# A change to a kernel

A Trainium2 kernel in raw Bass. Each change is traced through the code before it is run; then its result is given, and at the end why.

## The inputs

From the reference program:

~~~python
D_MODEL = 1024
BATCH = 1
SEQ = 256
DEPTH = 2
N_A_LAYERS = DEPTH // 2
N_B_LAYERS = DEPTH - N_A_LAYERS
M_HEADS = 4
M_DV = D_MODEL // M_HEADS
M_DK = M_DV // 2
M_CHUNK = 64
GATE_CAP = 15.0
M_QK_W = M_HEADS * M_DK
M_V_W = M_HEADS * M_DV
M_IN_COLS = 2 * M_QK_W + 2 * M_V_W + 2 * M_HEADS
M_SPLITS = [M_QK_W, 2 * M_QK_W, 2 * M_QK_W + M_V_W, 2 * M_QK_W + 2 * M_V_W, 2 * M_QK_W + 2 * M_V_W + M_HEADS]
A_HEAD_DIM = 64
A_Q_HEADS = D_MODEL // A_HEAD_DIM
A_KV_HEADS = 4
A_GROUP = A_Q_HEADS // A_KV_HEADS
WINDOW = 128
ROPE_DIM = A_HEAD_DIM // 4
ROPE_THETA = 500000.0
D_FF = 4 * D_MODEL
PLE_DIM = 256
LN_EPS = 1e-5
DEEPNORM_ALPHA = (2 * DEPTH) ** 0.25
DEEPNORM_BETA = (8 * DEPTH) ** -0.25
DEPTH_2 = 1
HEAD_DIM = 64
N_HEADS_NSA = 8
N_KV_NSA = 2
GROUP_NSA = N_HEADS_NSA // N_KV_NSA
N_HEADS_FOX = 8
MIX_WIDTH = (N_HEADS_NSA + N_HEADS_FOX) * HEAD_DIM
NSA_Q_W = N_HEADS_NSA * HEAD_DIM
NSA_KV_W = N_KV_NSA * HEAD_DIM
FOX_W = N_HEADS_FOX * HEAD_DIM
D_PLE = 256
def setup_inputs(seed=0):
    out = dict(first_inputs(seed))
    for name, value in second_inputs(seed + 1).items():
        if name != "x":
            out[name + "_2"] = value
    return out
def setup_inputs(seed=0):
    import zlib
    import numpy as np
    out = dict(_drawn_inputs(seed))
    spreads = {}
    factors = {'a_b_igate': 58.458,
     'a_head_norm_g': 8.0,
     'kv_b': 4.555,
     'b_b_q': 8.0,
     'b_sinks': 8.0,
     'ple_b_gate': 8.0,
     'ffn1_norm_2': 2.808,
     'q_norm_nsa_2': 4.938,
     'k_norm_cmp_2': 30.547,
     'k_norm_slc_2': 8.0,
     'k_norm_win_2': 8.0,
     'cmp_pos_k_2': 8.0,
     'cmp_pos_v_2': 25.809,
     'q_norm_fox_2': 4.44,
     'k_norm_fox_2': 3.766,
     'ffn2_norm_2': 4.224,
     'ple_gate_norm_2': 28.662,
     'ple_norm_2': 12.147,
     'out_norm_nsa_2': 3.624,
     'out_norm_fox_2': 3.8}
    for name, (base, spread) in spreads.items():
        noise = np.random.default_rng([zlib.crc32(name.encode()), seed]).standard_normal(out[name].shape)
        drawn = base * np.exp(spread * noise) if base else spread * noise
        out[name] = jnp.asarray(drawn.astype(out[name].dtype))
    for name, factor in factors.items():
        out[name] = (out[name] * factor).astype(out[name].dtype)
    return out
~~~

## The kernel

This version passes the check below. Parts that the changes do not touch are left out, as marked.

~~~python
import math
from contextlib import ExitStack
import numpy as np
import concourse.bass as bass
from concourse import mybir
F32 = mybir.dt.float32
F32R = mybir.dt.float32r
BF16 = mybir.dt.bfloat16
I32 = mybir.dt.int32
ALU = mybir.AluOpType
ACT = mybir.ActivationFunctionType
AX = mybir.AxisListType
P = 128
SEQ = 256
TT = SEQ // P
D = 1024
KT = D // P
BANK = 512
# ... lines 19 to 24 left out
M_HEADS, M_DK, M_DV, GATE_CAP = 4, 128, 256, 15.0
HD = 64
# ... lines 27 to 31 left out
N_Q, N_KV, FOX = 8, 2, 8
VSL, VWN, GA, VF, FL, VW = 0, 128, 256, 280, 792, 800
CMP_BLOCK, CMP_STRIDE, CMP_HID = 32, 16, 256
N_CMP = (SEQ - CMP_BLOCK) // CMP_STRIDE + 1
# ... lines 36 to 41 left out
        self.sem, self.total = sem, 0
class Chain:
    def __init__(self, eng, steps):
        self.eng, self.steps = eng, steps
    def do(self, ins):
        self.steps.total += 1
        ins.then_inc(self.steps.sem, 1)
        self.eng.wait_ge(self.steps.sem, self.steps.total)
# ... lines 50 to 115 left out
    half = lambda i: slice(4 * i, 4 * i + 4)
# ... lines 117 to 127 left out
    half = lambda i: slice(4 * i, 4 * i + 4)
# ... lines 129 to 145 left out
    slot_of, after, last, usual = [], [], None, []
# ... lines 147 to 167 left out
    out, at = [], 0
    if isinstance(K.loads[n], Joined):
        whole = joined(slot, K.loads[n][0].shape[1], sum(p.shape[2] for p in K.loads[n]))
        for src in K.loads[n]:
# ... lines 172 to 174 left out
    for src in K.loads[n]:
# ... lines 176 to 184 left out
        for dst, src in zip(pieces_in(K, n, K.ring[:, n % SLOTS, :]), K.loads[n]):
# ... lines 186 to 208 left out
        lo, hi = half_of(load_size(K, n), j)
# ... lines 210 to 219 left out
        lo, hi = half_of(load_size(K, n), j)
# ... lines 221 to 226 left out
def weights_here(K, pe, n, half=1):
# ... lines 228 to 238 left out
    return K.nc.tensor.matmul(out, x[1], w[0], start=False, stop=stop)
# ... lines 240 to 259 left out
        mm = product_low(K, out, xs(k), [x[:, k, :, :] for x in w], half == 1 and k == KT // 2 - 1)
# ... lines 261 to 265 left out
    for half in range(2):
        w = [joined(x, KT // 2, BANK) for x in parts_of(K, first + half)]
        tiles = [(k, half * KT // 2 + k, j) for k in range(KT // 2) for j in range(2)]
        cols = lambda j: slice((2 * q + j) * P, (2 * q + j + 1) * P)
# ... lines 270 to 285 left out
    cols = slice(q * P, (q + 1) * P)
    for half in range(2):
        w = [x.rearrange("p (g k n) -> p k g n", g=2, k=KT // 2) for x in parts_of(K, first + half)]
        weights_here(K, pe, first + half)
        tiles = [(k, half * KT // 2 + k, g) for k in range(KT // 2) for g in range(2)]
# ... lines 291 to 300 left out
def feed_forward(K, count, width, gated, tail, embedding=False, rows={}):
# ... lines 302 to 308 left out
    total = count * (2 + nd)
# ... lines 310 to 650 left out
class Tail:
    def __init__(self, K, kind, ready, order, gain=None, shift=None, step=None, column=None, lead=None, ready_x=False,
                 by_rstd=False):
        self.by_rstd = by_rstd
        self.ready_x, self.order = ready_x, order
        self.K, self.kind, self.ready, self.lead = K, kind, ready, lead
        self.gain, self.shift, self.step, self.column = gain, shift, step, column
        self.scaled = column is not None
        self.marks, self.row_loads = {}, list(K.row_loads)
        self.region, K.region = K.region, None
# ... lines 661 to 675 left out
        K.led = lead is not None
    def rows(self, eng, t, h):
        if self.kind == "layer" or self.step is not None:
            eng.wait_ge(self.K.rows_ready.sem, self.rows0 + 2 * t + h + 1)
        else:
            self.ready(eng, t, h)
# ... lines 682 to 687 left out
        K, nc = self.K, self.K.nc
# ... lines 689 to 754 left out
        K, nc = self.K, self.K.nc
# ... lines 756 to 777 left out
        K, nc = self.K, self.K.nc
# ... lines 779 to 801 left out
        K, nc = self.K, self.K.nc
# ... lines 803 to 817 left out
    def tiles(self, h):
        n = KT // 2
        return [(h * n + k, 1) for k in range(n)] if self.scaled else [(h * n, n)]
    def bank(self, t, h, first, n):
        at = first - h * KT // 2
        return self.K.psum[:, 4 + 2 * t + h, at * P:(at + n) * P].rearrange("p (k n) -> p k n", k=n)
    def scale(self, first):
        return self.K.cols[:, self.column + first:self.column + first + 1] if self.scaled else 1.0
# ... lines 826 to 1232 left out
def rotate_both(K, ch, x, table=1, done=None):
    nc = K.nc
    n = x.shape[2]
    at = table * TT * HALF
# ... lines 1237 to 1256 left out
            4: [(K.uqf[:, t, 512:1024], 0, 512)],
            5: [(K.uv2[:, t, VF:FL], 0, 512)]}[c]
# ... lines 1259 to 1265 stand in the diff
        self.ac0, self.vc0 = K.act_turned.total, K.dve_turned.total
        self.va0, self.og0, self.za0 = K.values_ready.total, K.group_out.total, K.z_added.total
        K.z_added.total += sum(x["add"] for x in groups)
        same = lambda i: [j for j in range(i) if banks[j] == banks[i]]
        self.prior = [same(i)[-1] if same(i) else None for i in range(self.n)]
        self.filled = [u["fill"] is not None and p is not None for u, p in zip(units, self.prior)]
        self.mw0 = K.mask_written.total
        K.mask_written.total += sum(self.filled)
        for signal in (K.scores_ready, K.masked_scores, K.probs_ready, K.probs_turned, K.values_ready):
            signal.total += self.n
# ... lines 1276 to 1282 stand in the diff
        return [(s, min(P, u["size"] - s)) for s in range(0, u["size"], P)]
    def copied(self, eng, i):
        if self.by_act[i]:
            eng.wait_ge(self.K.act_turned.sem, self.ac0 + sum(self.by_act[:i + 1]))
        else:
            eng.wait_ge(self.K.dve_turned.sem, self.vc0 + i + 1 - sum(self.by_act[:i + 1]))
    def pair(self, i):
        return self.K.psum[:, self.banks[i], :].rearrange("p (a n) -> p a n", a=2)[:, :, 0:self.units[i]["size"]]
    def joint_scores(self, pe, i):
        K, nc, n = self.K, self.K.nc, 2 * N_CMP
        pe.wait_ge(K.probs_ready.sem, self.pr0 + self.prior[i] + 1)
# ... lines 1294 to 1298 left out
        nc.tensor.matmul(K.psum[:, self.banks[i], 0:4 * n], K.ident16[:, :], mask, start=False, stop=True,
                         skip_group_check=True).then_inc(K.scores_ready.sem, 4)
    def joint_maximum(self, dve, ch, i):
        K, nc, n = self.K, self.K.nc, 8 * N_CMP
        by_head = lambda x: x.rearrange("p (h n) -> p h n", n=N_CMP)
        dve.wait_ge(K.scores_ready.sem, self.sc0 + i + 4)
        scores, top = by_head(K.psum[:, self.banks[i], 0:n]), K.neg_max[:, 2 * i:2 * i + 8]
        ch.do(nc.vector.tensor_reduce(top, scores, AX.X, ALU.max, negate=True))
        dve.wait_ge(K.probs_turned.sem, self.tu0 + i)
        nc.vector.tensor_tensor(by_head(K.cmp_probs[:, :]), scores, top.unsqueeze(2).broadcast_to([P, 8, N_CMP]),
                                ALU.add).then_inc(K.masked_scores.sem, 4)
    def joint_keep(self, dve, ch, i):
        K, nc = self.K, self.K.nc
        probs = K.cmp_probs[:, :].rearrange("p (h n) -> p h n", n=N_CMP)
        dve.wait_ge(K.probs_ready.sem, self.pr0 + i + 4)
        ch.do(nc.vector.tensor_reduce(K.sums[:, 2 * i:2 * i + 8], probs, AX.X, ALU.add))
        nc.vector.tensor_tensor(probs, probs, self.units[i]["keep"].unsqueeze(1).broadcast_to([P, 8, N_CMP]),
                                ALU.mult).then_inc(K.probs_kept.sem, 4)
    def scores(self, pe, i):
        K, nc, two = self.K, self.K.nc, self.units[i:i + 2]
# ... lines 1319 to 1321 left out
        for n, u in enumerate(two):
            if self.filled[i + n]:
                pe.wait_ge(K.mask_written.sem, self.mw0 + sum(self.filled[:i + n + 1]))
            elif self.prior[i + n] is not None:
                pe.wait_ge(K.probs_ready.sem, self.pr0 + self.prior[i + n] + 1)
# ... lines 1327 to 1333 left out
        for n, u in enumerate(two):
# ... lines 1335 to 1337 left out
            if u["size"] == P and u["fill"] is not None:
                whole = K.psum[:, self.banks[i + n], :].rearrange("p (a n) -> p a n", a=2)
                nc.tensor.matmul(whole[:, :, P:SEQ], K.ident16[:, :],
                                 K.window16[:, 0:P].unsqueeze(1).broadcast_to([P, 2, P]), start=False, stop=False,
                                 skip_group_check=True)
            if u["bias"] is not None:
                for a in range(2):
                    nc.tensor.matmul(out[:, a, :], *u["bias"][a], start=False, stop=False, skip_group_check=True)
            lo, mask = u["mask"]
            w = mask.shape[1]
            nc.tensor.matmul(out[:, :, lo:lo + w], K.ident16[:, :], mask.unsqueeze(1).broadcast_to([P, 2, w]),
                             start=False, stop=True, skip_group_check=True).then_inc(K.scores_ready.sem, 1)
    def turn(self, pe, i):
        K, nc, u = self.K, self.K.nc, self.units[i]
        if u["joint"]:
            pe.wait_ge(K.probs_kept.sem, self.kp0 + self.kept(i) + 4)
            self.copied(pe, i - 1)
            nc.tensor.transpose(K.psum[0:8 * N_CMP, self.turn_bank, 0:P], K.cmp_probs[:, :],
# ... lines 1356 to 1361 stand in the diff
            for j, (s, w) in enumerate(self.tiles(u)):
                tr = nc.tensor.transpose(K.psum[0:w, self.turn_bank, (2 * a + j) * P:(2 * a + j + 1) * P],
                                         self.probs[:, i % 3, a, s:s + w], K.ident[:, :])
        tr.then_inc(K.probs_turned.sem, 1)
    def values(self, pe, i):
        K, nc, u = self.K, self.K.nc, self.units[i]
# ... lines 1368 to 1374 stand in the diff
        if i % 4 == 0 and i >= 4:
            pe.wait_ge(K.group_out.sem, self.og0 + i // 4)
        for a in range(2):
# ... lines 1378 to 1401 stand in the diff
            nc.vector.tensor_copy(dst, src).then_inc(K.dve_turned.sem, 1)
    def exponentials(self, act, i):
        K, nc, u = self.K, self.K.nc, self.units[i]
        if u["joint"]:
            act.wait_ge(K.masked_scores.sem, self.ms0 + i + 4)
            nc.scalar.activation(K.cmp_probs[:, :], K.cmp_probs[:, :], ACT.Exp).then_inc(K.probs_ready.sem, 4)
            return
        act.wait_ge(K.masked_scores.sem, self.ms0 + i + 1)
# ... lines 1410 to 1415 left out
        e.then_inc(K.probs_ready.sem, 1)
    def fill(self, act, i):
        K, nc, u = self.K, self.K.nc, self.units[i]
        act.wait_ge(K.probs_ready.sem, self.pr0 + self.prior[i] + 1)
        nc.scalar.activation(self.pair(i), u["fill"].unsqueeze(1).broadcast_to([P, 2, u["size"]]),
                             ACT.Copy).then_inc(K.mask_written.sem, 1)
    def maximum(self, dve, ch, i):
        K, nc, u = self.K, self.K.nc, self.units[i]
        if u["joint"]:
# ... lines 1425 to 1427 left out
        first, second = u["cols"]
        top = K.neg_max[:, first:second + 1:second - first]
        m = nc.vector.tensor_reduce(top, self.pair(i), AX.X, ALU.max, negate=True)
        if u["sink"] is not None:
            ch.do(m)
# ... lines 1433 to 1450 stand in the diff
    def shares_of(self, dve, ch, g):
        K, nc = self.K, self.K.nc
        dve.wait_ge(K.probs_ready.sem, self.pr0 + 4 * g + 4)
# ... lines 1454 to 1462 stand in the diff
    def group(self, dve, ch, g):
        K, nc = self.K, self.K.nc
        dve.wait_ge(K.values_ready.sem, self.va0 + 4 * g + 4)
# ... lines 1466 to 1476 stand in the diff
        else:
            part = K.group_tmp2[:, :].rearrange("p (h d) -> p h d", d=HD)
            nc.vector.tensor_tensor(part, out, r, ALU.mult).then_inc(K.group_out.sem, 1)
            dve.wait_ge(K.group_out.sem, self.og0 + g + 1)
            nc.vector.tensor_tensor(z, z, part, ALU.add).then_inc(K.z_added.sem, 1)
            dve.wait_ge(K.z_added.sem, self.za0 + sum(x["add"] for x in self.groups[:g + 1]))
class Input:
    def __init__(self, K, src, buf):
        self.K, self.src, self.buf = K, src, buf
# ... lines 1486 to 1491 left out
        K = self.K
        sp.dma_start(self.buf[:, :, :], self.src.rearrange("(t p) d -> p t d", p=P)).then_inc(K.p_loaded, 16)
    def pe(self, pe):
        K, nc = self.K, self.K.nc
        pe.wait_ge(K.p_loaded, 16 * self.loads)
        for k in range(PLE // P):
            for t in range(TT):
                tr = nc.tensor.transpose(K.psum[:, 6 + k, t * P:(t + 1) * P], self.buf[:, t, k * P:(k + 1) * P],
                                         K.ident[:, :])
            tr.then_inc(K.input_turned.sem, 1)
# ... lines 1502 to 1504 left out
        K, nc = self.K, self.K.nc
# ... lines 1506 to 1508 left out
    def dve(self, dve):
        K, nc = self.K, self.K.nc
        for k in range(PLE // P):
            dve.wait_ge(K.input_high.sem, self.high0 + k + 1)
            nc.vector.tensor_tensor(K.pT[1][:, k, :], K.psum[:, 6 + k, 0:SEQ], K.pT[0][:, k, :].bitcast(F32),
                                    ALU.subtract).then_inc(K.input_low.sem, 1)
class OutProduct:
    def __init__(self, K, first, stat=None):
        self.K, self.first, self.sums0 = K, first, K.sums_ready.total
# ... lines 1518 to 1524 left out
    def step(self, pe, load, t, k, low=None):
        K, n = self.K, self.first + load
# ... lines 1527 to 1537 left out
    def piece(self, pe, load, t, h, low=None):
        K, n = self.K, self.first + load
# ... lines 1540 to 1543 left out
        if low:
            pe.wait_ge(K.z_low.sem, low)
# ... lines 1546 to 1551 left out
    def last(self, pe, load, t, h, low=None):
        K, n = self.K, self.first + load
# ... lines 1554 to 1557 left out
        if low:
            pe.wait_ge(K.z_low.sem, low)
# ... lines 1560 to 1565 left out
def sink_mixer(K, a, tail):
# ... lines 1567 to 1569 left out
    led, K.led = K.led, False
# ... lines 1571 to 1575 left out
    scale = HD ** -0.5
    filled0, took0 = K.filled.total, K.dve_took.total
    K.filled.total += 3
    K.dve_took.total += 6
    heads0, tile0, tile_act0 = K.heads_ready.total, K.tile_turned.total, K.tile_act.total
# ... lines 1581 to 1591 stand in the diff
                size = (t + 1) * P
# ... lines 1593 to 1612 stand in the diff
        yield "dense", 0, 1, 1, range(2)
        yield "dense", 0, 1, 1, range(2, 4)
# ... lines 1615 to 1617 left out
        yield "tiles", 0
        yield "tiles", 2
        yield "tiles", 1
# ... lines 1621 to 1625 left out
        yield "dense", 1, 1, 1, range(2)
        yield "dense", 1, 1, 1, range(2, 4)
# ... lines 1628 to 1692 stand in the diff
        yield "last", 3, 0, 1
    def act_steps():
# ... lines 1695 to 1700 left out
        yield "tiles", 0
        yield "tiles", 2
# ... lines 1703 to 1708 stand in the diff
        yield "high", 5, 1
        yield "high", 6, 0
        yield "turn", 0
        yield "high", 6, 1
        yield "turn", 1
        yield "scores", 2
# ... lines 1715 to 1726 stand in the diff
        yield "turn", 4
# ... lines 1728 to 1761 stand in the diff
        yield "high", 9, 1
# ... lines 1763 to 1774 stand in the diff
        yield "take", 0, 0
        yield "low", 2, 1
        yield "take", 0, 1
        yield "rotate", 0
        yield "low", 3, 0
        yield "low", 3, 1
# ... lines 1781 to 1835 stand in the diff
        w = A_KV_HEADS * HD
        sp.wait_ge(K.logits_ready.sem, logit0)
        for lo, src in ((0, a["b_b_q"][0][768:1024]), (w, a["kv_b"][w:2 * w])):
            sp.dma_start(K.rows[:, 0, lo:lo + w], src.partition_broadcast(P)).then_inc(K.row_loaded[0], 16)
# ... lines 1840 to 1845 left out
    def _(pe):
        for step, *args in pe_steps():
            if step == "dense":
# ... lines 1849 to 1865 left out
                if c == 2 and half == 0 and ks[0] == 0:
                    pe.wait_ge(K.dve_took.sem, took0 + t + 1)
# ... lines 1868 to 1878 left out
            elif step == "tiles":
                i, = args
                tile, chunk = TILES[i]
# ... lines 1882 to 1889 stand in the diff
                            c = 256 + (tile + j) * P
                            src = K.uq1b[:, t, c:c + P]
                        else:
                            src = K.twice1[:, t, tile + j - 8, :, :].rearrange("p a d -> p (a d)")
                        tr = nc.tensor.transpose(K.psum[:, TILE1_BANK[i], (2 * j + t) * P:(2 * j + t + 1) * P], src,
                                                 K.ident[:, :])
                tr.then_inc(K.tile_turned.sem, 1)
            elif step == "scores":
                i, = args
                pe.wait_ge(K.tile_act.sem, tile_act0 + (3, 4, 5, 6)[i // 4])
# ... lines 1900 to 1902 left out
            elif step == "values":
# ... lines 1904 to 1932 stand in the diff
                load, t, h = args
                pe.wait_ge(K.z_high.sem, zh0 + load + 1)
# ... lines 1935 to 1941 stand in the diff
                load, h = args
# ... lines 1943 to 1945 left out
    def _(act):
        for step, *args in act_steps():
            if step == "high":
                split_half_high(K, act, first + args[0], args[1])
            elif step == "tiles":
# ... lines 1951 to 1954 left out
                if tile < 8:
                    m = nc.scalar.activation(K.attT1[:, tile:tile + 2, :], src, ACT.Copy, scale=scale)
                else:
                    m = nc.scalar.activation(K.keys1[:, tile - 8:tile - 6, :], src, ACT.Copy)
                m.then_inc(K.tile_act.sem, 1)
# ... lines 1960 to 1965 left out
            elif step == "sink":
# ... lines 1967 to 1975 stand in the diff
        follow.act(act)
    @block.vector
    def _(dve):
        ch = Chain(dve, K.dve_step)
        for step, *args in dve_steps():
            if step == "low":
                split_half_low(K, dve, first + args[0], args[1])
            elif step == "take":
# ... lines 1984 to 2002 left out
                m.then_inc(K.dve_took.sem, 1)
            elif step == "rotate":
                c, = args
                lo, hi = ((0, 512), (512, 768), (768, 1280))[c]
                dve.wait_ge(K.dve_took.sem, took0 + 2 * c + 2)
                rotate_both(K, ch, K.uq1b[:, :, lo:hi].rearrange("p t (h d) -> p t h d", d=HD), 0,
# ... lines 2009 to 2013 left out
            elif step == "scores":
# ... lines 2015 to 2024 stand in the diff
                nc.vector.scalar_tensor_tensor(K.x[:, t, :], K.x[:, t, :], ALPHA, K.rows[:, 2, :], ALU.mult,
                                               ALU.add).then_inc(K.residual_ready.sem, 1)
                dve.wait_ge(K.residual_ready.sem, res0 + t + 1)
            elif step == "zturn":
# ... lines 2029 to 2035 stand in the diff
        follow.dve(dve)
# ... lines 2037 to 2039 left out
    K.residual_ready.total += 2
    return block
def nsa_mixer(K, a, tail):
# ... lines 2043 to 2045 left out
    led, K.led = K.led, False
# ... lines 2047 to 2061 left out
    tile0, tile_act0 = K.tile_turned.total, K.tile_act.total
# ... lines 2063 to 2066 left out
    zt0, zh0, zl0 = K.z_turned.total, K.z_high.total, K.z_low.total
# ... lines 2068 to 2100 left out
    units, groups = [], []
    kinds = [("slc", 0), ("win", 0), ("slc", 1), ("cmp", 0), ("win", 1), ("cmp", 1), ("fox", 0), ("fox", 1)]
    for kind, t in kinds:
        q0, q1 = t * P, (t + 1) * P
        size = (t + 1) * P
        values = lambda at: [K.uv2[:, s, at:at + HD] for s in range(t + 1)]
        for n in range(4):
            kv, half = n // 2, n % 2
            pairs, rows = (2 * kv, 2 * kv + 1), slice(half * HD, (half + 1) * HD)
            two = [2 * pair + half for pair in pairs]
            u = dict(q=[K.attT2[rows, (12 if kind == "fox" else 0) + pair, q0:q1] for pair in pairs], size=size,
                     mask=(t * P, K.window16[:, P:SEQ]), bias=None, keep=None, sink=None, fill=None, joint=False,
                     cols=[2 * len(units) // 8 * 8 + h for h in two])
# ... lines 2114 to 2125 left out
        gate = None
        if kind != "fox":
            which = ("cmp", "slc", "win").index(kind)
            gate = K.uv2[:, t, GA:VF].rearrange("p (h c) -> p h c", c=3)[:, :, which]
        groups.append(dict(z=z, gate=gate, add=kind in ("win", "cmp")))
    at = Units(K, units, groups, K.probs2, K.probsT2,
               banks=[(2 if i < 24 else 4) + i % 2 for i in range(32)], turn_bank=6,
               value_bank=7, by_act=[True] * 32)
    out = OutProduct(K, first + OUT)
    given = Input(K, a["p_2"][0, 0], K.p2)
    K.region = K.values_ready.sem, at.va0 + len(units)
# ... lines 2137 to 2139 left out
    TILE_BANK = [2, 3, 6, 7, 1, 0, 1, 0]
# ... lines 2141 to 2157 left out
        yield "tiles", 2
# ... lines 2159 to 2164 left out
        yield "tiles", 0
        yield "tiles", 1
# ... lines 2167 to 2176 left out
        yield "tiles", 3
# ... lines 2178 to 2242 left out
        yield "tiles", 4
        yield "zturn", 0, 0
        yield "tiles", 5
        yield "values", 18
        yield "tiles", 6
        yield "values", 19
        yield "turn", 20
        yield "tiles", 7
# ... lines 2251 to 2307 left out
        yield "tiles", 2
        yield "silu", 0
        yield "high", 9, 1
        yield "tiles", 0
        yield "tiles", 1
# ... lines 2313 to 2324 left out
        yield "tiles", 3
# ... lines 2326 to 2379 left out
        yield "tiles", 4
        yield "zturn", 0, 0
        yield "tiles", 5
        yield "tiles", 6
        yield "turn", 20
        yield "tiles", 7
# ... lines 2386 to 2620 left out
            elif step == "tiles":
# ... lines 2622 to 2804 left out
            elif step == "tiles":
# ... lines 2806 to 2846 left out
        ch = Chain(dve, K.dve_step)
# ... lines 2848 to 3067 left out
def mlstm_mixer(K, a, tail):
    nc = K.nc
    H, W = M_HEADS, 3 * P
# ... lines 3071 to 3079 left out
    K.col_of, n = {}, 0
    for name, vec in lists:
        K.col_of[name] = n
        n += vec.shape[0] // P
    K.n_cols = n
    K.small_loads = len(lists) + 9
# ... lines 3086 to 3091 left out
    K.region = K.values_ready.sem, H
    follow = tail(out.ready)
    bank = lambda c, t: 2 * ((c + 1) % 2) + t
    TILE_BANK, TILES = [6, 7], [(0, 1), (2, 7)]
    Z_BANK = ((4, 5), (6, 7))
    def gated_before(c, t):
        return sum(len(mlstm_gated(K, b, s)) for b in range(c + 1) for s in range(TT) if (b, s) <= (c, t))
# ... lines 3099 to 3111 left out
        yield "tiles", 0
# ... lines 3113 to 3123 left out
        yield "tiles", 1
# ... lines 3125 to 3180 left out
        yield "tiles", 0
# ... lines 3182 to 3253 left out
        yield "tiles", 1
# ... lines 3255 to 3299 left out
        for dst, src in zip(pieces_in(K, 0, K.ring[:, 0, :]), K.loads[0]):
# ... lines 3301 to 3411 left out
            elif step == "tiles":
# ... lines 3413 to 3497 left out
        for dst, src in zip(pieces_in(K, 0, K.ring[:, 0, :]), K.loads[0]):
# ... lines 3499 to 3520 left out
            elif step == "tiles" and args[0] == 0:
# ... lines 3522 to 3579 left out
    def _(dve):
        ch = Chain(dve, K.dve_step)
# ... lines 3582 to 3594 left out
        for step, *args in dve_steps():
            if step == "low":
                split_half_low(K, dve, first + args[0], args[1])
            elif step == "xturn":
                pair, = args
                dve.wait_ge(K.input_high.sem, pair + 1)
                hi, lo = [x[:, 2 * pair:2 * pair + 2, :] for x in K.xT]
# ... lines 3602 to 3611 left out
            elif step == "tiles" and args[0] == 1:
# ... lines 3613 to 3687 left out
            elif step == "zturn":
                t, part = args
                dve.wait_ge(K.z_high.sem, 2 * part + t + 1)
                for k in range(4):
                    kk = 4 * part + k
                    dst = [x[:, kk, t * P:(t + 1) * P] for x in (K.zT, K.xT)[part]]
# ... lines 3694 to 3702 left out
        def select(made, out, src, pattern, base, mult, fill, op=ALU.is_ge):
# ... lines 3704 to 3791 left out
def embed(K, tail, gate_bias=None, gain=None, rows={}, parts=()):
# ... lines 3793 to 3799 left out
    took0 = K.act_took.total
# ... lines 3801 to 3814 left out
    def columns(h, c):
        lo, hi = (0, BANK) if c is None else (c * BANK // 2, (c + 1) * BANK // 2)
        return slice(h * BANK + lo, h * BANK + hi)
    def gate_product(eng, h, t, c=None):
# ... lines 3819 to 3830 left out
        for r, lo, vec in parts:
# ... lines 3832 to 3835 left out
    def _(pe):
        def gate_piece(h, half, t, i, c=None):
            cols = slice(0, BANK) if c is None else slice(c * BANK // 2, (c + 1) * BANK // 2)
# ... lines 3839 to 3875 left out
    def _(act):
# ... lines 3877 to 3882 left out
        def sigmoid(h, t, c=None):
# ... lines 3884 to 3891 left out
            nc.scalar.activation(K.z[:, t, s], src, ACT.Sigmoid,
                                 scale=K.rstd[:, t:t + 1] if gate_bias is None else 1.0).then_inc(
# ... lines 3894 to 3910 left out
        ch = Chain(dve, K.dve_step)
# ... lines 3912 to 3965 left out
def build(nc, a, out):
    K = Kit()
    K.nc = nc
    with ExitStack() as ctx:
        def sb(name, shape, dt=F32):
# ... lines 3971 to 3973 left out
        K.ring = sb("ring", [P, SLOTS, SLOT])
        K.w_both = sb("w_both", [P, 2, PARTS, SLOT], F32R)
        K.wh, K.wl = [K.w_both[:, i, :, :] for i in range(2)]
        K.x = sb("x", [P, TT, D])
        K.xT_both = sb("xT", [P, 2, KT, SEQ], F32R)
        K.xT = [K.xT_both[:, i, :, :] for i in range(2)]
        shared = (nc.sbuf_base + 31) // 32 * 32
        K.spare = sb("spare", [P, 2 * HIDT])
        K.hidT = [nc.alloc_sbuf_tensor_at(name, [P, 2, 4, SEQ], F32R, offset=shared + 4 * i * HIDT)
                  for i, name in enumerate(("hidT_high", "hidT_low"))]
        K.z = sb("z", [P, TT, D])
        K.rows = sb("rows", [P, ROWS, D])
        K.psum = ctx.enter_context(nc.psum_tensor("psum", [P, NBANK, BANK], F32))
        K.ident = sb("ident", [P, P])
        K.sel = K.spare[:, 4 * SEQ:4 * SEQ + FOX * P].rearrange("p (f n) -> p f n", f=FOX)
        K.sel16 = sb("sel16", [P, FOX, P], BF16)
        K.fox16 = sb("fox16", [P, SEQ], BF16)
        K.fox_mid = sb("fox_mid", [FOX, SEQ], BF16)
        K.fox_rest = sb("fox_rest", [FOX, SEQ])
        K.ones = sb("ones", [P, SEQ])
        K.minus_half = sb("minus_half", [P, 32])
        K.causal = sb("causal", [P, SEQ])
# ... lines 3996 to 4026 left out
        def cut(at, rows, *shape):
            n = int(np.prod(shape))
            assert at + n <= ARENA, (at, n)
            view = arena[0:rows, at:at + n]
            names = "abcd"[:len(shape)]
            return view.rearrange(f"p ({' '.join(names)}) -> p {' '.join(names)}",
                                  **dict(zip(names, shape))) if len(shape) > 1 else view
# ... lines 4034 to 4045 left out
        K.v_ext = cut(6168, P, TT, M_HEADS, M_DV + 1)
        K.decayed = cut(8224, P, 2, 3 * P)
# ... lines 4048 to 4053 left out
        K.uqa = cut(0, P, TT, 1024)
        K.uqf = cut(2048, P, TT, 1024)
        K.uv2 = cut(4096, P, TT, VW)
# ... lines 4057 to 4063 stand in the diff
        K.p2 = cut(2048, P, TT, PLE)
        rows_flat = K.rows[:, :, :].rearrange("p r n -> p (r n)")
        K.probs2 = rows_flat[:, 2048:2048 + 6 * SK].rearrange("p (b a n) -> p b a n", b=3, a=2)
        K.gates2 = K.spare[0:FOX, HIDT + 1200:HIDT + 1200 + 3 * SEQ].rearrange("p (g n) -> p g n", g=3)
# ... lines 4068 to 4074 stand in the diff
        K.p1 = cut(0, P, TT, PLE)
        K.zT8 = [h[:, :, :, :].rearrange("p b j n -> p (b j) n") for h in K.hidT]
# ... lines 4077 to 4105 left out
        K.dve_took = Signal(sem("dve_took"))
# ... lines 4107 to 4274 left out
~~~

## The check

Each version is built for the chip and then run in the instruction-level simulator with its race detector on. The run must end, and the outputs must be finite and agree with the reference within bounds. A version can fail by a data race, a semaphore race, a deadlock, NaN or inf, wrong values, a read of memory that it has not written, or a refusal by the build. The simulator fills memory that was never written with NaN and refuses most reads of bytes that still belong to an earlier tile. The race detector takes semaphore waits and drains, with what follows from them, as order. Queue order serves between TensorE's matmuls and transposes, except in the row-tile case below; on another engine it does not order a compute instruction's write after an earlier compute instruction's read, whatever the distance. It also counts as data races, when nothing orders them, two engines on one PSUM bank and 32-partition quadrant, reads included; two matmuls from different row tiles of one tiling mode into one bank and quadrant; and two Pool instructions in which different Q7 cores both read or both write the same 16 partitions, the cores being counted from each operand's start partition. A wait on an engine's compute instruction covers its earlier compute instructions. Most reads of SBUF or PSUM bytes last written under another tensor's name are refused, padding included.

## Change 1, to the kernel above

~~~diff
--- before.py
+++ after.py
@@ -1259,7 +1259,7 @@
 class Units:
     def __init__(self, K, units, groups, probs, probsT, banks, turn_bank, value_bank, by_act):
         self.K, self.units, self.groups, self.n = K, units, groups, len(units)
-        self.probs, self.probsT = probs, probsT
+        self.probs, self.probsT, self.depth = probs, probsT, len(probsT)
         self.banks, self.turn_bank, self.value_bank, self.by_act = banks, turn_bank, value_bank, by_act
         self.sc0, self.ms0, self.pr0 = K.scores_ready.total, K.masked_scores.total, K.probs_ready.total
         self.kp0, self.tu0 = K.probs_kept.total, K.probs_turned.total
@@ -1276,7 +1276,7 @@
         K.probs_kept.total += self.kept(self.n)
         K.act_turned.total += sum(by_act)
         K.dve_turned.total += self.n - sum(by_act)
-        K.group_out.total += self.n // 4
+        K.group_out.total += len(groups)
     def kept(self, i):
         return sum(1 for u in self.units[:i] if u["keep"] is not None)
     def tiles(self, u):
@@ -1356,6 +1356,8 @@
                                 K.ident[:, :]).then_inc(K.probs_turned.sem, 4)
             return
         pe.wait_ge(K.probs_ready.sem, self.pr0 + i + 1)
+        if u["keep"] is not None:
+            pe.wait_ge(K.probs_kept.sem, self.kp0 + self.kept(i) + 1)
         if i >= 1:
             self.copied(pe, i - 1)
         for a in range(2):
@@ -1368,7 +1370,7 @@
         if u["joint"]:
             self.copied(pe, i + 3)
             pe.wait_ge(K.group_out.sem, self.og0 + i // 4)
-            nc.tensor.matmul(K.psum[:, self.value_bank, :], self.probsT[0:8 * N_CMP, i % 2, 0:P],
+            nc.tensor.matmul(K.psum[:, self.value_bank, :], self.probsT[i % self.depth][0:8 * N_CMP, 0:P],
                              K.cmp_values[0:8 * N_CMP, :], start=True, stop=True).then_inc(K.values_ready.sem, 4)
             return
         self.copied(pe, i)
@@ -1378,24 +1380,37 @@
             for j, (s, w) in enumerate(self.tiles(u)):
                 at = u["cols"][a] % 8 * HD
                 mm = nc.tensor.matmul(K.psum[:, self.value_bank, at:at + HD],
-                                      self.probsT[:, i % 2, (2 * a + j) * P:(2 * a + j + 1) * P],
+                                      self.probsT[i % self.depth][:, (2 * a + j) * P:(2 * a + j + 1) * P],
                                       u["v"][a][j], start=(j == 0), stop=(j == len(self.tiles(u)) - 1))
         mm.then_inc(K.values_ready.sem, 1)
+    def turned_values(self, pe, i, taken):
+        K, nc, two = self.K, self.K.nc, self.units[i:i + 2]
+        self.copied(pe, i + 1)
+        if i % 4 == 0 and i >= 4:
+            pe.wait_ge(K.z_low.sem, taken + i // 4)
+        tiles, t = self.tiles(two[0]), i // 2 % 2
+        out = K.psum[:, self.value_bank, :].rearrange("p (a q) -> p a q", a=2)[:, :, t * P:(t + 1) * P]
+        for j in range(len(tiles)):
+            for n, u in enumerate(two):
+                probs = self.probsT[(i + n) % self.depth].rearrange("p (a j q) -> p a j q", a=2, j=2)
+                mm = nc.tensor.matmul(out[n * HD:(n + 1) * HD, :, :], u["v"][0][j], probs[:, :, j, :],
+                                      start=t == 0, stop=j == len(tiles) - 1, skip_group_check=True)
+        mm.then_inc(K.values_ready.sem, 2)
     def copy(self, eng, i):
         K, nc, u = self.K, self.K.nc, self.units[i]
         eng.wait_ge(K.probs_turned.sem, self.tu0 + i + (4 if u["joint"] else 1))
-        if i >= 2:
-            eng.wait_ge(K.values_ready.sem, self.va0 + i - 1)
+        if i >= self.depth:
+            eng.wait_ge(K.values_ready.sem, self.va0 + i - self.depth + 1)
         if u["joint"]:
-            nc.scalar.activation(self.probsT[0:8 * N_CMP, i % 2, 0:P], K.psum[0:8 * N_CMP, self.turn_bank, 0:P],
+            nc.scalar.activation(self.probsT[i % self.depth][0:8 * N_CMP, 0:P], K.psum[0:8 * N_CMP, self.turn_bank, 0:P],
                                  ACT.Copy).then_inc(K.act_turned.sem, 4)
             return
         w = min(P, u["size"])
         if u["size"] > P:
-            src, dst = K.psum[:, self.turn_bank, :], self.probsT[:, i % 2, :]
+            src, dst = K.psum[:, self.turn_bank, :], self.probsT[i % self.depth]
         else:
             src, dst = [z.rearrange("p (a j q) -> p a j q", a=2, j=2)[:, :, 0, :]
-                        for z in (K.psum[0:w, self.turn_bank, :], self.probsT[0:w, i % 2, :])]
+                        for z in (K.psum[0:w, self.turn_bank, :], self.probsT[i % self.depth][0:w, :])]
         if self.by_act[i]:
             nc.scalar.activation(dst, src, ACT.Copy).then_inc(K.act_turned.sem, 1)
         else:
@@ -1433,18 +1448,30 @@
             h = u["sink"]
             m = nc.vector.tensor_tensor(top, top, K.neg_sinks[:, h:h + 3:2], ALU.min)
         m.then_inc(K.masked_scores.sem, 1)
-    def sink_logit(self, dve, g):
+    def sink_logit(self, dve, p):
         K, nc = self.K, self.K.nc
-        dve.wait_ge(K.masked_scores.sem, self.ms0 + 4 * g + 4)
-        rows = lambda x: x[:, 8 * g:8 * g + 8].rearrange("p (t h) -> p t h", t=TT)
-        nc.vector.tensor_tensor(rows(K.sink_share), rows(K.neg_max),
-                                K.neg_sinks[:, 4 * g:4 * g + 4].unsqueeze(1).broadcast_to([P, TT, 4]),
-                                ALU.subtract).then_inc(K.sink_logits.sem, 1)
-    def sink_exponential(self, act, g):
+        dve.wait_ge(K.masked_scores.sem, self.ms0 + 2 * p + 2)
+        g = p // 2
+        nc.vector.tensor_tensor(K.sink_share[:, 4 * p:4 * p + 4], K.neg_max[:, 4 * p:4 * p + 4],
+                                K.neg_sinks[:, 4 * g:4 * g + 4], ALU.subtract).then_inc(K.sink_logits.sem, 1)
+    def sink_exponential(self, act, p):
         K, nc = self.K, self.K.nc
-        act.wait_ge(K.sink_logits.sem, g + 1)
-        s = K.sink_share[:, 8 * g:8 * g + 8]
+        act.wait_ge(K.sink_logits.sem, p + 1)
+        s = K.sink_share[:, 4 * p:4 * p + 4]
         nc.scalar.activation(s, s, ACT.Exp).then_inc(K.sink_shares.sem, 1)
+    def scale(self, dve, ch, p):
+        K, nc = self.K, self.K.nc
+        dve.wait_ge(K.probs_ready.sem, self.pr0 + 2 * p + 2)
+        dve.wait_ge(K.sink_shares.sem, p + 1)
+        s = K.sums[:, 4 * p:4 * p + 4]
+        ch.do(nc.vector.tensor_tensor(s, s, K.sink_share[:, 4 * p:4 * p + 4], ALU.add))
+        ch.do(nc.vector.reciprocal(s, s))
+        for i in (2 * p, 2 * p + 1):
+            u = self.units[i]
+            for a, col in enumerate(u["cols"]):
+                probs = self.probs[:, i % 3, a, 0:u["size"]]
+                m = nc.vector.tensor_scalar(probs, probs, K.sums[:, col:col + 1], None, ALU.mult)
+            m.then_inc(K.probs_kept.sem, 1)
     def keep(self, dve, ch, i):
         if self.units[i]["joint"]:
             self.joint_keep(dve, ch, i)
@@ -1454,9 +1481,6 @@
         if self.units[4 * g]["joint"]:
             dve.wait_ge(K.probs_kept.sem, self.kp0 + self.kept(4 * g) + 4)
         s = K.sums[:, 8 * g:8 * g + 8]
-        if self.units[4 * g]["sink"] is not None:
-            dve.wait_ge(K.sink_shares.sem, g + 1)
-            ch.do(nc.vector.tensor_tensor(s, s, K.sink_share[:, 8 * g:8 * g + 8], ALU.add))
         ch.do(nc.vector.reciprocal(K.recip[:, :], s))
         if self.groups[g]["gate"] is not None:
             ch.do(nc.vector.tensor_tensor(K.recip[:, :], K.recip[:, :], self.groups[g]["gate"], ALU.mult))
@@ -1466,11 +1490,7 @@
         out = K.psum[:, self.value_bank, :].rearrange("p (h d) -> p h d", d=HD)
         z = self.groups[g]["z"]
         r = K.recip[:, :].unsqueeze(2).broadcast_to([P, 8, HD])
-        if len(z.shape) == 4:
-            out = out.rearrange("p (t h) d -> p t h d", t=TT)
-            r = K.recip[:, :].rearrange("p (t h) -> p t h", t=TT).unsqueeze(3).broadcast_to([P, TT, 4, HD])
-        else:
-            z = z.rearrange("p (h d) -> p h d", d=HD)
+        z = z.rearrange("p (h d) -> p h d", d=HD)
         if not self.groups[g]["add"]:
             nc.vector.tensor_tensor(z, out, r, ALU.mult).then_inc(K.group_out.sem, 1)
             dve.wait_ge(K.group_out.sem, self.og0 + g + 1)
@@ -1581,11 +1601,10 @@
     K.heads_ready.total += 3
     K.tile_turned.total += 6
     K.tile_act.total += 6
-    zt0, zh0, zl0, res0 = K.z_turned.total, K.z_high.total, K.z_low.total, K.residual_ready.total
-    K.z_turned.total += 4
+    zh0, zl0, res0 = K.z_high.total, K.z_low.total, K.residual_ready.total
     K.z_high.total += 4
     K.z_low.total += 4
-    units, groups = [], []
+    units = []
     for g in range(4):
         for t in range(TT):
             for half in range(2):
@@ -1593,20 +1612,18 @@
                 rows = slice(half * HD, (half + 1) * HD)
                 units.append(dict(q=[K.attT1[rows, pair, t * P:(t + 1) * P] for pair in (2 * g, 2 * g + 1)],
                                   k=[K.keys1[rows, g, 0:size]] * 2, size=size, bias=None,
-                                  keep=None, sink=4 * g + half, joint=False,
+                                  keep=True, sink=4 * g + half, joint=False,
                                   cols=[8 * g + 4 * t + half + 2 * a for a in range(2)],
                                   mask=(0, K.window16[:, P:SEQ] if t == 0 else K.window16[:, :]),
                                   fill=K.window16[:, P:SEQ] if t == 0 else K.window16[:, :],
                                   v=[[K.uv1b[:, s, g * HD:(g + 1) * HD] for s in range(t + 1)]] * 2))
-        groups.append(dict(z=K.z[:, :, 256 * g:256 * (g + 1)].rearrange("p t (h d) -> p t h d", d=HD), gate=None,
-                           add=False))
-    at = Units(K, units, groups, K.probs1, K.probsT1, banks=[4 + i % 2 for i in range(16)], turn_bank=6, value_bank=7, by_act=[True] * 16)
+    at = Units(K, units, [], K.probs1, K.probsT1, banks=[4 + i % 2 for i in range(16)], turn_bank=6, value_bank=7, by_act=[True] * 16)
     out = OutProduct(K, first + OUT, lambda kk, t: [x[:, kk, t * P:(t + 1) * P] for x in K.zT8])
     given = Input(K, a["p"][1, 0], K.p1)
     K.region = K.values_ready.sem, at.va0 + len(units)
     follow = tail(out.ready)
     dense_bank = lambda c, t: 2 * (c % 2) + t
-    TILE1_BANK, Z1_BANK = [6, 7, 4, 2, 2, 3], [3, 2, 4, 5]
+    TILE1_BANK = [6, 7, 4, 2, 2, 3]
     TILES = [(8, 0), (10, 0), (0, 0), (2, 1), (4, 2), (6, 2)]
     def pe_steps():
         yield "dense", 0, 0, 1, range(4)
@@ -1628,65 +1645,53 @@
         yield "dense", 2, 0, 1, range(2)
         yield "turn", 1
         yield "scores", 2
-        yield "values", 0
         yield "tiles", 3
         yield "dense", 2, 0, 0, range(2)
         yield "turn", 2
         yield "dense", 2, 0, 1, range(2, 4)
         yield "scores", 4
-        yield "values", 1
+        yield "values", 0
         yield "turn", 3
         yield "dense", 2, 1, 1, range(2)
         yield "values", 2
-        yield "values", 3
         yield "dense", 2, 0, 0, range(2, 4)
         yield "turn", 4
         yield "scores", 6
-        yield "zturn", 0
-        yield "values", 4
         yield "turn", 5
         yield "dense", 2, 1, 0, range(2)
         yield "dense", 2, 1, 0, range(2, 4)
         yield "turn", 6
         yield "dense", 2, 1, 1, range(2, 4)
         yield "turn", 7
-        yield "values", 5
+        yield "values", 4
+        yield "out", 0, 0, 0
         yield "values", 6
-        yield "out", 0, 0, 0
-        yield "values", 7
         yield "tiles", 4
         yield "out", 0, 0, 1
-        yield "zturn", 1
         yield "scores", 8
         yield "tiles", 5
         yield "out", 1, 0, 1
         yield "turn", 8
         yield "out", 1, 0, 0
         yield "scores", 10
-        yield "values", 8
         yield "turn", 9
         yield "out", 0, 1, 0
-        yield "values", 9
+        yield "values", 8
         yield "turn", 10
         yield "out", 0, 1, 1
         yield "scores", 12
         yield "turn", 11
         yield "values", 10
-        yield "values", 11
         yield "turn", 12
         yield "scores", 14
         yield "turn", 13
-        yield "values", 12
         yield "out", 1, 1, 1
         yield "turn", 14
-        yield "values", 13
-        yield "zturn", 2
+        yield "values", 12
         yield "turn", 15
         yield "values", 14
-        yield "values", 15
         yield "out", 1, 1, 0
         yield "given",
-        yield "zturn", 3
         yield "out", 2, 0, 1
         yield "out", 2, 0, 0
         yield "last", 3, 0, 0
@@ -1703,6 +1708,7 @@
         yield "tiles", 1
         yield "scores", 0
         yield "scores", 1
+        yield "sink", 0
         yield "high", 5, 0
         yield "mask", 2
         yield "mask", 3
@@ -1715,12 +1721,14 @@
         yield "mask", 4
         yield "tiles", 3
         yield "scores", 3
+        yield "sink", 1
         yield "turn", 2
         yield "mask", 5
-        yield "sink", 0
         yield "turn", 3
+        yield "zturn", 0
         yield "scores", 4
         yield "scores", 5
+        yield "sink", 2
         yield "mask", 6
         yield "mask", 7
         yield "high", 7, 0
@@ -1728,34 +1736,36 @@
         yield "turn", 5
         yield "scores", 6
         yield "mask", 8
-        yield "sink", 1
-        yield "zturn", 0
         yield "scores", 7
+        yield "sink", 3
         yield "turn", 6
         yield "mask", 9
         yield "high", 7, 1
         yield "high", 8, 0
         yield "turn", 7
+        yield "zturn", 1
         yield "tiles", 4
         yield "high", 8, 1
-        yield "zturn", 1
         yield "scores", 8
         yield "tiles", 5
         yield "mask", 10
         yield "scores", 9
+        yield "sink", 4
         yield "mask", 11
         yield "turn", 8
         yield "scores", 10
         yield "turn", 9
         yield "mask", 12
-        yield "sink", 2
         yield "scores", 11
+        yield "sink", 5
         yield "turn", 10
         yield "mask", 13
         yield "scores", 12
         yield "mask", 14
         yield "turn", 11
+        yield "zturn", 2
         yield "scores", 13
+        yield "sink", 6
         yield "mask", 15
         yield "high", 9, 0
         yield "turn", 12
@@ -1763,12 +1773,11 @@
         yield "turn", 13
         yield "scores", 14
         yield "scores", 15
+        yield "sink", 7
         yield "turn", 14
         yield "turn", 15
-        yield "sink", 3
-        yield "zturn", 2
+        yield "zturn", 3
         yield "given",
-        yield "zturn", 3
     def dve_steps():
         yield "residual", 0
         yield "low", 2, 0
@@ -1781,55 +1790,59 @@
         yield "low", 4, 0
         yield "scores", 0
         yield "scores", 1
+        yield "sink", 0
+        yield "scale", 0
         yield "low", 4, 1
         yield "take", 1, 0
         yield "take", 1, 1
         yield "rotate", 1
         yield "scores", 2
         yield "scores", 3
-        yield "sink", 0
+        yield "sink", 1
+        yield "scale", 1
         yield "low", 5, 0
-        yield "shares", 0
         yield "scores", 4
         yield "scores", 5
+        yield "sink", 2
+        yield "scale", 2
+        yield "zturn", 0
         yield "low", 5, 1
         yield "low", 6, 0
         yield "low", 6, 1
         yield "low", 7, 0
-        yield "group", 0
         yield "scores", 6
         yield "scores", 7
-        yield "sink", 1
+        yield "sink", 3
+        yield "scale", 3
         yield "take", 2, 0
         yield "take", 2, 1
-        yield "zturn", 0
         yield "rotate", 2
-        yield "shares", 1
-        yield "group", 1
         yield "low", 7, 1
         yield "scores", 8
+        yield "scores", 9
+        yield "sink", 4
+        yield "scale", 4
         yield "zturn", 1
-        yield "scores", 9
         yield "low", 8, 0
         yield "scores", 10
         yield "scores", 11
-        yield "sink", 2
-        yield "shares", 2
+        yield "sink", 5
+        yield "scale", 5
         yield "scores", 12
         yield "scores", 13
-        yield "group", 2
+        yield "sink", 6
+        yield "scale", 6
+        yield "zturn", 2
         yield "scores", 14
         yield "scores", 15
+        yield "sink", 7
+        yield "scale", 7
         yield "low", 8, 1
-        yield "sink", 3
         yield "low", 9, 0
         yield "low", 9, 1
-        yield "shares", 3
-        yield "zturn", 2
-        yield "group", 3
         yield "residual", 1
+        yield "zturn", 3
         yield "given",
-        yield "zturn", 3
     block = Stage()
     @block.sync
     def _(sp):
@@ -1882,8 +1895,6 @@
                 pe.wait_ge(K.heads_ready.sem, heads0 + chunk + 1)
                 if i == 3:
                     pe.wait_ge(K.dve_took.sem, took0 + 4)
-                elif i == 5:
-                    pe.wait_ge(K.z_low.sem, zl0 + 1)
                 for j in range(2):
                     for t in range(TT):
                         if tile < 8:
@@ -1904,29 +1915,13 @@
                 if args[0] == 0:
                     pe.wait_ge(K.tile_act.sem, tile_act0 + 3)
                     pe.wait_ge(K.dve_took.sem, took0 + 4)
-                at.values(pe, *args)
-            elif step == "zturn":
-                g, = args
-                pe.wait_ge(K.group_out.sem, at.og0 + g + 1)
-                if g == 0:
-                    pe.wait_ge(K.dve_took.sem, took0 + 4)
-                elif g == 1:
-                    pe.wait_ge(K.tile_act.sem, tile_act0 + 5)
-                else:
-                    pe.wait_ge(K.probs_ready.sem, at.pr0 + 16)
-                for j in range(2):
-                    for t in range(TT):
-                        c = (2 * g + j) * P
-                        tr = nc.tensor.transpose(K.psum[:, Z1_BANK[g], (2 * j + t) * P:(2 * j + t + 1) * P],
-                                                 K.z[:, t, c:c + P], K.ident[:, :])
-                tr.then_inc(K.z_turned.sem, 1)
+                at.turned_values(pe, args[0], zl0)
             elif step == "out":
                 load, t, h = args
                 pe.wait_ge(K.z_high.sem, zh0 + load + 1)
                 if load == 0:
                     pe.wait_ge(K.dve_took.sem, took0 + 6)
                     if t == 1:
-                        pe.wait_ge(K.z_low.sem, zl0 + 2)
                         pe.wait_ge(K.tile_act.sem, tile_act0 + 6)
                 out.piece(pe, load, t, h, zl0 + load + 1)
             elif step == "last":
@@ -1935,7 +1930,7 @@
                 out.piece(pe, load, t, h, zl0 + load + 1)
             elif step == "given":
                 pe.wait_ge(K.act_turned.sem, at.ac0 + 16)
-                pe.wait_ge(K.group_out.sem, at.og0 + 4)
+                pe.wait_ge(K.z_low.sem, zl0 + 4)
                 given.pe(pe)
         def own(step, *args):
             if step == "last":
@@ -1967,9 +1962,9 @@
                 at.sink_exponential(act, *args)
             elif step == "zturn":
                 g, = args
-                act.wait_ge(K.z_turned.sem, zt0 + g + 1)
+                act.wait_ge(K.values_ready.sem, at.va0 + 4 * g + 4)
                 nc.scalar.activation(K.zT8[0][:, 2 * g:2 * g + 2, :],
-                                     K.psum[:, Z1_BANK[g], :].rearrange("p (j n) -> p j n", j=2),
+                                     K.psum[:, 7, :].rearrange("p (j n) -> p j n", j=2),
                                      ACT.Copy).then_inc(K.z_high.sem, 1)
             elif step == "given":
                 given.act(act)
@@ -2015,10 +2010,8 @@
                 at.maximum(dve, ch, *args)
             elif step == "sink":
                 at.sink_logit(dve, *args)
-            elif step == "shares":
-                at.shares_of(dve, ch, *args)
-            elif step == "group":
-                at.group(dve, ch, *args)
+            elif step == "scale":
+                at.scale(dve, ch, *args)
             elif step == "residual":
                 t, = args
                 row_here(K, dve, 2, row_loads)
@@ -2029,7 +2022,7 @@
                 g, = args
                 dve.wait_ge(K.z_high.sem, zh0 + g + 1)
                 hi, lo = [x[:, 2 * g:2 * g + 2, :] for x in K.zT8]
-                nc.vector.tensor_tensor(lo, K.psum[:, Z1_BANK[g], :].rearrange("p (j n) -> p j n", j=2),
+                nc.vector.tensor_tensor(lo, K.psum[:, 7, :].rearrange("p (j n) -> p j n", j=2),
                                         hi.bitcast(F32), ALU.subtract).then_inc(K.z_low.sem, 1)
             elif step == "given":
                 given.dve(dve)
@@ -4057,7 +4050,7 @@
         K.attT2 = cut(5696, P, 16, SEQ)
         K.keys2 = cut(5696 + 4 * SEQ, P, 4, SEQ)
         K.keysF = K.spare[:, 0:4 * SEQ].rearrange("p (j n) -> p j n", j=4)
-        K.probsT2 = cut(0, P, 2, 512)
+        K.probsT2 = [cut(at, P, 512) for at in (0, 512)]
         K.group_tmp2 = cut(1024, P, 512)
         K.squares2 = K.z[:, :, 512:1024]
         K.squares3 = [cut(at, P, 512) for at in (1536, 2560, 3072, 3584)]
@@ -4068,7 +4061,7 @@
         K.uq1b = cut(0, P, TT, QA_W)
         K.probs1 = cut(2560, P, 3, 2, SK)
         K.uv1b = cut(4192, P, TT, A_KV_HEADS * HD)
-        K.probsT1 = cut(4704, P, 2, 512)
+        K.probsT1 = [cut(at, P, 512) for at in (4704, 5216, 8864, 9376)]
         K.attT1 = cut(5792, P, 8, SEQ)
         K.keys1 = cut(7840, P, A_KV_HEADS, SEQ)
         K.twice1 = K.z[:, :, 512:1024].rearrange("p t (h a d) -> p t h a d", a=2, d=HD)
~~~

### Trace

1. Diff in order.
 - `Units.__init__`: new `depth`; `group_out.total` grows by `len(groups)`.
 - `turn`: an extra wait on `probs_kept`.
 - `values`, `copy`: `probsT` becomes a list indexed `i % self.depth`.
 - `turned_values`: new; writes the value bank (7) transposed, `values_ready` by 2.
 - `sink_logit`, `sink_exponential`: per pair p, 4 columns each. `scale`: new, on DVE, normalises `probs` in place.
 - `shares_of`, `group`: sink and 4-D branches removed.
 - `sink_mixer`: `z_turned` removed, `keep=True`, no groups, `Z1_BANK` removed, three schedules rewritten, waits in tiles/out/given changed, zturn reads bank 7.
 - `probsT2` becomes a two-entry list, same bytes; `probsT1` gets four slots at 4704, 5216, 8864, 9376.

2. Counts. The NSA user has 8 groups and 32 units, so `len(groups)` = 8 = 32//4, unchanged; the sink mixer adds 0 and no longer increments `group_out`. `kept(16)` = 16, and `scale` does one `probs_kept` increment per unit, 8 × 2 = 16. `turned_values` runs 8 times by 2, so `values_ready` reaches 16 = n. `z_turned` lost both its total and its increments. For depth 2 the copy wait `va0 + i - self.depth + 1` is the old `i - 1`. Counts agree.

3. Is the transposed product right? Unit i = 4g+2t+half. For i=0: t=0, one tile, `start=t==0` true, outputs at partitions 0–63 and 64–127, columns a·256+0..127. For i=2: t=1, two tiles, start false, columns a·256+128..255. Does the second half accumulate onto old data? The Trainium skill's PSUM page says `first_mm` clears the whole bank on the quadrants written, and a matmul without it overwrites where the bit is clear. The t=0 matmuls cleared quadrants 0–1 and 2–3 separately and set only their own columns, so at t=1 tile j=0 overwrites and j=1 adds. Both matmuls contract from partition 0, so no differing row tiles arise. Bank content is [half·64+d, a, q]; head half+2a of group g is z column (2g+a)·128+half·64+d, which is exactly `zT8[:, 2g+a, :]`. Correct.

4. Operands. `u["v"][0][j]` is [128, 64] fp32 stationary, `probs[:, :, j, :]` is [128, 2, 128] moving, 256 columns out. Unwritten bytes? Slots 0 and 1 always hold t=0 units, where the copy writes only j=0 and the matmul reads only j=0; slots 2 and 3 hold t=1 units and are written whole. Legal and initialised.

5. Bank 7 order. ACT zturn waits `va0 + 4g + 4`; DVE zturn waits `z_high` g+1; PE at i=4,8,12 waits `z_low` zl0+1,2,3; given waits zl0+4 before bank 7 and `act_turned` 16 before bank 6. Tile 1 also uses bank 7: values 0 waits `tile_act0 + 3`. ACT, DVE and PE never overlap there.

6. Banks 2 and 3 after removed waits. Tile 4 follows tile 3 in bank 2; scores 4 earlier on PE waited `tile_act0 + 4`, so ACT has read tile 3. Tile 5 in bank 3 dropped `z_low`; the zturn that lived there is gone, and `dve_took` 4 was waited at tiles 3. Out with t=1 keeps `tile_act0 + 6`. These close.

7. `scale` for p=0: waits `probs_ready` 2 and `sink_shares` 1; add and reciprocal each go through `ch.do`, so the pointer scalar is not read stale, the DRAIN hazard the VectorE page warns of. Columns 8g+4t+half+2a lie in 4p..4p+3; sinks 4g..4g+3 match the four heads. In-place elementwise multiply has identical input and output. PE turn i waits `probs_kept` kp0+i+1. The exponential that refills slot i%3 has its wait among left-out lines; any refill had to follow turn i already, and turn i now follows the scale, so DVE's write is ordered. The sum of exponentials plus exp(sink−max) is the right denominator; `neg_max − neg_sinks` gives that exponent.

8. Copies at depth 4. ACT turn 4 waits `values_ready` 1, met by 2 after values 0; turn 5 waits 2; turn 6 waits 3, met at 4 by values 2; turn 15 waits 12, met by values 10. All sources are PE in one order, so no ambiguous increment.

9. Deadlock, first trips. ACT scores 0, 1, sink 0 directly follow; DVE sink 0 precedes scale 0, so PE turn 0 gets its wait. PE turn 2 needs scale 1, which needs ACT scores 2, tiles 3, scores 3, sink 1; PE issued scores 2 and tiles 3 earlier. ACT turn 3 follows PE scores 4, whose masks 4, 5 precede it. ACT zturn 0 needs values 2, behind dense 2,1,1 range(2), needing low 5,0, which DVE does before scores 4. No cycle.

10. Middle. DVE scale 2 needs ACT scores 5 and sink 2, after zturn 0, whose needs are met. PE turn 6 needs scale 3: ACT scores 6, 7, sink 3 come before ACT turn 6, needing turns 3 and 4 for their slots. DVE low 7,0 needs ACT high 7,0, placed after mask 7 and behind PE's dense 2,0, already issued before turn 4. Values 6 gives 8, then ACT zturn 1, tiles 4, so PE scores 8 gets tile_act 5. PE out 1,0,1 needs DVE zturn 1 after scale 4, needing ACT scores 9 and sink 4; tiles 5 was issued by PE just before. Free.

11. Last trips. ACT scores 12, mask 14, turn 11, zturn 2 (values 10), scores 13, sink 6: DVE scale 6 then frees PE turn 12. Mask 15 precedes PE scores 14. Scale 7 frees turns 14 and 15; values 12 waits zl0+3, DVE zturn 2 after scale 6. Values 14, ACT zturn 3, DVE zturn 3 after residual 1, then PE given. DVE and ACT issue given after zturn 3. It ends.

12. Arena. `keys1` is 7840+1024 = 8864, so new slots are 8864..9375 and 9376..9887; `attT1` at 5792..7839 is clear. The printed sink-mixer cuts do not overlap them. Does 9888 fit `ARENA`? `attT2` already reaches 5696+4096 = 9792, and 9888 is 96 floats more. The constant is left out; printed lines cannot settle it.

13. Weighing. The riskiest new access is the start-false write at t=1 in bank 7, closed by the zero-region rule and the `z_low` wait. The residual doubt is the unseen arena limit, a build refusal if exceeded. No fault follows from the printed lines, so the forecast is a pass.

Verdict before the run: it passes the check (chance of passing: 83 in 100).

### Result

The version passed the check.

## Why change 1 passed

A near version deadlocked:

~~~text
DeadlockException: Deadlock detected!
simulate(): machine quiescent with 22 timeline(s) still parked — deadlock:
  core 0 I-10560: parked on SemWait { wait: SyncWait { sync_type: semaphore, id: 126, ant_name: Some("input_high"), wait_mode: sem_ge_imm, wait_value: Some(7), wait_reg: None }, receive_overhead_ns: 7 }
  core 0 I-12061: parked on SemWait { wait: SyncWait { sync_type: semaphore, id: 122, ant_name: Some("stat_ready"), wait_mode: sem_ge_imm, wait_value: Some(5), wait_reg: None }, receive_overhead_ns: 35 }
[cut]
~~~

From that version to this one:

~~~diff
--- before.py
+++ after.py
@@ -1777,6 +1777,6 @@
         yield "turn", 14
         yield "turn", 15
+        yield "zturn", 3
         yield "given",
-        yield "zturn", 3
     def dve_steps():
         yield "residual", 0
@@ -1842,6 +1842,6 @@
         yield "low", 9, 1
         yield "residual", 1
+        yield "zturn", 3
         yield "given",
-        yield "zturn", 3
     block = Stage()
     @block.sync
~~~

The order of the last `yield "zturn", 3` against `yield "given",` on ACT and DVE is where it could most easily have broken. PE's "given" now waits `pe.wait_ge(K.z_low.sem, zl0 + 4)` before its transposes into banks 6 and 7. The fourth `z_low` increment is DVE's zturn 3, which itself waits for the fourth `z_high`, from ACT's zturn 3. Because both engines now run zturn 3 before "given", the wait can be met.

In the near version ACT and DVE stood at "given" first. DVE's given waits on `input_high`, which needs ACT's given, and that in turn needs PE's transposes. PE sat at the `z_low` wait, so the cycle closed. The message shows a wait for `input_high` ≥ 7; that this is DVE's given is likely, since the cut list does not name the engines. The `stat_ready` wait is likely a later consequence.

The rule is from the code: each engine runs its queue in order. The old order was safe because given then waited for `group_out` and zturn 3 used `Z1_BANK[g]` = bank 5, not bank 7.

On a chip. No chip run of this version is shown, and a pass in the simulator leaves that open.

The trace in hindsight. The forecast was right. Step 11 decided it: "ACT zturn 3, DVE zturn 3 after residual 1, then PE given", the order whose reverse deadlocked. Step 7 rested on a left-out line for the slot refill, and step 12 on the left-out `ARENA`; the pass settles both for this build and simulator, 9376 + 512 = 9888 included. Step 10 took ACT's "scores" waits partly from left-out lines.

To carry over. When a change makes one engine's step wait for a signal that used to come later, check that each engine producing it issues the producing step before any of its own steps that need the waiting step.
